# A change to a kernel

A Trainium2 kernel in Tile for eight cores. Each change is traced through the code before it is run; then its result is given, and at the end why.

## The inputs

From the reference program:

~~~python
D_MODEL = 1024
BATCH = 1
SEQ = 256
DEPTH = 1
MIX_WIDTH = D_MODEL
HEAD_DIM = 64
ATTN_WIDTH = MIX_WIDTH // 2
N_ATTN_HEADS = ATTN_WIDTH // HEAD_DIM
CONV_WIDTH = MIX_WIDTH - ATTN_WIDTH
CONV_GROUPS = 8
CONV_KERNEL = 31
MOBA_BLOCK = 256
MOBA_TOPK = 3
Q_CHUNK = 32
N_BUCKETS = 32
MAX_DISTANCE = 1024
FFN_HIDDEN = 2816
FFN_CONV = 3
EPS = 1e-6
NEG = -1e30
kernel_name = "hymba_moba_conformer_convffn_adaln"
_drawn_inputs = setup_float32
def setup_float32(seed: int = 0) -> dict:
    key = jax.random.key(0)
    ks = jax.random.split(key, 20)
    D, F = D_MODEL, FFN_HIDDEN
    n_in = 3 * ATTN_WIDTH + 2 * CONV_WIDTH
    nrm = jax.random.normal
    f32 = jnp.float32
    return {
        "x": nrm(ks[0], (BATCH, SEQ, D), f32),
        "c": nrm(ks[1], (BATCH, D), f32),
        "rel_bias": 0.5 * nrm(ks[2], (N_ATTN_HEADS, N_BUCKETS), f32),
        "ada_w": 0.5 * D ** -0.5 * nrm(ks[3], (DEPTH, D, 6 * D), f32),
        "ada_b": 0.02 * nrm(ks[4], (DEPTH, 6 * D), f32),
        "norm1_g": 1.0 + 0.05 * nrm(ks[5], (DEPTH, D), f32),
        "w_in": D ** -0.5 * nrm(ks[6], (DEPTH, D, n_in), f32),
        "q_norm_g": 1.0 + 0.05 * nrm(ks[7], (DEPTH, HEAD_DIM), f32),
        "k_norm_g": 1.0 + 0.05 * nrm(ks[8], (DEPTH, HEAD_DIM), f32),
        "conv_dw_w": CONV_KERNEL ** -0.5 * nrm(ks[9], (DEPTH, CONV_KERNEL, CONV_WIDTH), f32),
        "conv_dw_b": 0.02 * nrm(ks[10], (DEPTH, CONV_WIDTH), f32),
        "conv_norm_g": 1.0 + 0.05 * nrm(ks[11], (DEPTH, CONV_WIDTH), f32),
        "conv_norm_b": 0.02 * nrm(ks[12], (DEPTH, CONV_WIDTH), f32),
        "w_out": MIX_WIDTH ** -0.5 * nrm(ks[13], (DEPTH, MIX_WIDTH, D), f32),
        "norm2_g": 1.0 + 0.05 * nrm(ks[14], (DEPTH, D), f32),
        "w_up": D ** -0.5 * nrm(ks[15], (DEPTH, D, 2 * F), f32),
        "ffn_dw_w": FFN_CONV ** -0.5 * nrm(ks[16], (DEPTH, FFN_CONV, 2 * F), f32),
        "ffn_dw_b": 0.02 * nrm(ks[17], (DEPTH, 2 * F), f32),
        "w_down": F ** -0.5 * nrm(ks[18], (DEPTH, F, D), f32),
    }
def setup_float32(seed=0):
    import zlib
    import numpy as np
    out = dict(_drawn_inputs(seed))
    spreads = {}
    factors = {'rel_bias': 2.933,
     'ada_b': 2.775,
     'norm1_g': 6.585,
     'q_norm_g': 8.0,
     'k_norm_g': 8.0,
     'conv_dw_b': 8.0,
     'conv_norm_g': 7.189,
     'conv_norm_b': 29.733,
     'norm2_g': 3.757,
     'ffn_dw_b': 8.0}
    for name, (base, spread) in spreads.items():
        noise = np.random.default_rng([zlib.crc32(name.encode()), seed]).standard_normal(out[name].shape)
        drawn = base * np.exp(spread * noise) if base else spread * noise
        out[name] = __import__('jax').numpy.asarray(drawn.astype(out[name].dtype))
    for name, factor in factors.items():
        out[name] = (out[name] * factor).astype(out[name].dtype)
    return out
def setup_inputs():
    return {k: jnp.asarray(v).astype(jnp.bfloat16) for k, v in setup_float32(0).items()}
~~~

## The kernel

This version passes the check below.

~~~python
import numpy as np
import concourse.bass as bass
from concourse import mybir
AF = mybir.ActivationFunctionType
ALU = mybir.AluOpType
AX = mybir.AxisListType
BF = mybir.dt.bfloat16
FH = mybir.dt.float16
F32 = mybir.dt.float32
ALL8 = ("core_a", "core_b", "hbm")
BUCKET_STARTS = [0, 1, 2, 3, 4, 5, 6, 7, 8, 9, 10, 11, 12, 13, 14, 15, 16, 21, 27, 35, 46, 59, 77, 99, 128, 166, 216]
EPS = 1e-6
def input_shard_spec():
    return {
        "c": (None, ALL8),
        "rel_bias": (ALL8, None),
        "ada_w": (None, ALL8, None),
        "conv_dw_w": (None, None, ALL8),
        "conv_dw_b": (None, ALL8),
        "conv_norm_g": (None, ALL8),
        "conv_norm_b": (None, ALL8),
        "w_out": (None, None, ALL8),
        "w_down": (None, None, ALL8),
    }
def _onehot():
    import ml_dtypes
    oh = np.zeros((33, 384), np.float32)
    starts = np.array(BUCKET_STARTS)
    for j in range(384):
        d = j - 127
        oh[int(np.searchsorted(starts, d, side="right")) - 1 if d >= 0 else 32, j] = 1.0
    return oh.astype(ml_dtypes.bfloat16)
def _eye():
    import ml_dtypes
    return np.eye(128, dtype=np.float32).astype(ml_dtypes.bfloat16)
def kernel(tc, ins, outs):
    nc = tc.nc
    out = outs[0]
    V, S, G, T, SP = nc.vector, nc.scalar, nc.gpsimd, nc.tensor, nc.sync
    pid = SP.partition_id()
    oh_dram = nc.inline_tensor(_onehot(), name="t5_onehot")
    rank_dram = nc.inline_tensor(np.repeat(np.eye(8, dtype=np.float32)[:, None, :], 128, axis=1), name="rank_onehot")
    eye_dram = nc.inline_tensor(_eye(), name="eye128")
    ET = mybir.EngineType
    with tc.sbuf_pool(name="sb", bufs=1) as sb, tc.psum_pool(name="ps", bufs=1) as pp, tc.tile_pool(name="dr", bufs=1, space=bass.MemoryType.DRAM) as dr:
        with tc.manual_schedule(engines={ET.PE, ET.Activation, ET.DVE, ET.Pool, ET.SP}):
            body(tc, ins, out, V, S, G, T, SP, pid, sb, pp, dr, oh_dram, rank_dram, eye_dram)
def body(tc, ins, out, V, S, G, T, SP, pid, sb, pp, dr, oh_dram, rank_dram, eye_dram):
    def st(shape, dt, name):
        return sb.tile(shape, dt, name=name)
    def mm(name):
        return pp.tile([128, 512], F32, name=name, tag="mm", bufs=6)
    def sm(name):
        return pp.tile([128, 512], F32, name=name, tag="sm", bufs=2)
    def after(inst, *earlier):
        for e in earlier:
            tc.add_manual_dep(inst.ins, e.ins.name, mybir.DependencyInfo(mybir.DependencyClass.Sync, mybir.DependencyReason.DATA), reason="order")
        return inst
    c_t = st([128, 1], BF, "c_t")
    ada = st([128, 6144], BF, "ada")
    x_t = st([128, 2, 1024], BF, "x_t")
    eyeb = st([128, 128], BF, "eyeb")
    win = st([128, 8, 5, 64], BF, "win")
    stg1 = st([56, 128], BF, "stg1")
    stgA = st([16, 128], BF, "stgA")
    stgB = st([128, 128], BF, "stgB")
    stg3 = st([128, 736], BF, "stg3")
    oh = st([33, 384], BF, "oh")
    relc = st([33, 1], BF, "relc")
    rk = st([128, 8], F32, "rk")
    xo = st([128, 2, 128], BF, "xo")
    wout = st([128, 8, 128], BF, "wout")
    wupf = st([128, 5664], BF, "wup")
    wup = wupf[:, 0:5632].rearrange("p (k j n) -> p k j n", k=8, j=2)
    wdn = st([128, 3, 8, 128], BF, "wdn")
    m1s = st([128, 16], F32, "m1s")
    m1r = st([128, 8, 16], F32, "m1r")
    m2s = st([128, 32], F32, "m2s")
    m2r = st([128, 8, 32], F32, "m2r")
    ys = st([128, 256], BF, "ys")
    yr = st([128, 8, 256], BF, "yr")
    zs = st([128, 256], BF, "zs")
    zr = st([128, 8, 256], BF, "zr")
    qs = st([128, 2], F32, "qs")
    qr = st([128, 8, 2], F32, "qr")
    PT = ((0, 128), (128, 128))
    hr = [[st([128, (8, 8, 6)[i], 128], BF, f"hr{a}{i}") for i in range(3)] for a in range(2)]
    fs = [st([128, 128], BF, f"fs{a}") for a in range(2)]
    fr = [st([128, 8, 128], BF, f"fr{a}") for a in range(2)]
    onef = st([128, 384], FH, "onef")
    V.memset(onef[:], 1.0)
    V.memset(relc[32:33, :], -1e30)
    V.memset(stgA[0:1, 0:64], 0.0)
    V.memset(stgB[:], 0.0)
    V.memset(stg3[:], 0.0)
    SP.dma_start(out=ada[:, 0:1024], in_=ins["ada_w"][0, :, 0:1024])
    S.dma_start(out=c_t[:], in_=ins["c"][0].rearrange("(p o) -> p o", o=1))
    SP.dma_start(out=x_t[:, 0, :], in_=ins["x"][0, 0:128, :])
    SP.dma_start(out=ada[:, 1024:2048], in_=ins["ada_w"][0, :, 1024:2048])
    S.preload_act_table_set("natural_log_exp_and_others")
    S.dma_start(out=stg1[0:48, :], in_=ins["ada_b"][0].rearrange("(r f) -> r f", f=128))
    S.dma_start(out=x_t[:, 1, 0:768], in_=ins["x"][0, 128:256, 0:768])
    SP.dma_start(out=x_t[:, 1, 768:1024], in_=ins["x"][0, 128:256, 768:1024])
    S.dma_start(out=eyeb[:], in_=eye_dram[:])
    wi = ins["w_in"][0].rearrange("(k p) (j n) -> p k j n", p=128, j=5)[:, :, :, bass.ds(pid * 64, 64)]
    SP.dma_start(out=win[:, :, 2, :], in_=wi[:, :, 1, :])
    G.dma_start(out=stg1[48:56, :], in_=ins["norm1_g"][0].rearrange("(r f) -> r f", f=128))
    G.dma_start(out=relc[0:32, :], in_=ins["rel_bias"][0].rearrange("(p o) -> p o", o=1))
    G.dma_start(out=stgA[0:1, 64:128], in_=ins["conv_dw_w"][0, 0:1, :])
    G.dma_start(out=stgA[1:16, :].rearrange("s (two c) -> s two c", two=2), in_=ins["conv_dw_w"][0, 1:31, :].rearrange("(s two) c -> s two c", two=2))
    G.dma_start(out=oh[:], in_=oh_dram[:])
    fpar = st([128, 6, 4], F32, "fpar")
    mhalf = st([128, 2], F32, "mhalf")
    G.memset(fpar[:], 0.0)
    G.memset(mhalf[:], -0.5)
    o64 = st([128, 128], BF, "o64")
    csq = st([128, 256], BF, "csq")
    qk = st([128, 2, 256], FH, "qk")
    keK = st([128, 256], BF, "keK")
    keQ = st([128, 256], BF, "keQ")
    cvb = st([128, 1], FH, "cvb")
    v_t = st([128, 2, 128], BF, "v_t")
    yn = st([128, 2, 128], BF, "yn")
    cw = st([128, 16, 128], FH, "cw")
    bd = st([128, 128], BF, "bd")
    oneb = st([128, 128], BF, "oneb")
    ok1 = st([128, 1], BF, "ok1")
    epst = st([128, 1], F32, "epst")
    ainp = st([128, 288], FH, "ainp")
    V.memset(epst[:], EPS)
    V.memset(oneb[:], 1.0)
    V.memset(o64[:], 1.0 / 64)
    V.memset(csq[0:64, :], 0.0)
    V.memset(qk[64:128, :, :], 0.0)
    V.memset(cvb[0:64, :], 0.0)
    V.memset(v_t[:, :, 64:128], 1.0)
    V.memset(yn[:, :, 64:128], 0.0)
    V.memset(cw[:, :, 0:64], 0.0)
    V.memset(ok1[:], 1.0 / 1024)
    V.memset(keK[64:128, :], 0.0)
    V.memset(keQ[0:64, :], 0.0)
    V.memset(ainp[:, 0:32], 0.0)
    G.memset(wupf[:, 5632:5664], 0.0)
    V.memset(bd[:], 0.0)
    V.memset(bd[0:64, 0:64], 1.0 / 64)
    V.memset(bd[64:128, 64:128], 1.0 / 64)
    def warm(n, w=256, p=None):
        p = mm("warm") if p is None else p
        for _ in range(n):
            T.matmul(p[:, 0:w], lhsT=onef[:, 0:128], rhs=onef[:, 0:w], start=True, stop=True)
    with tc.collective(
        replica_groups=[list(range(8))],
        shared_outs=[m1r[:], m2r[:], yr[:], zr[:], qr[:], *[t[:] for h in hr for t in h], *[t[:] for t in fr]],
        sems=20,
    ) as cc:
        sems = cc.sems
        def send(dst, src, i):
            n = cc.remote_dma_broadcast_einops(dst, src, remote_sem=sems[i], repeat="R p f -> S p R f")
            cc.wait_inc(sems[i], n, acquire=[dst])
        ce = st([128, 1], F32, "ce")
        cs = st([128, 1], FH, "cs")
        S.activation(ce[:], c_t[:], AF.Exp, scale=-1.0)
        V.tensor_scalar(out=ce[:], in0=ce[:], scalar1=1.0, scalar2=None, op0=ALU.add)
        V.reciprocal(ce[:], ce[:])
        V.tensor_tensor(out=cs[:], in0=c_t[:], in1=ce[:], op=ALU.mult)
        par = st([128, 56], F32, "par")
        hpA = st([128, 16], BF, "hpA")
        cenf = st([128, 128], FH, "cenf")
        cen = cenf[:, 64:128]
        G.memset(cenf[:, 0:64], 0.0)
        G.dma_start(out=stgB[0:1, 64:128], in_=ins["q_norm_g"][:])
        G.dma_start(out=stgB[1:2, 0:64], in_=ins["k_norm_g"][:])
        G.dma_start(out=stgB[2:3, 64:128], in_=ins["conv_dw_b"][:])
        G.dma_start(out=stgB[3:4, 64:128], in_=ins["conv_norm_g"][:])
        psm = sm("psm")
        warm(16)
        for i in range(16):
            if i == 8:
                warm(1)
            psml = T.matmul(psm[:, i:i + 1], lhsT=ada[:, i * 128:(i + 1) * 128], rhs=cs[:], start=True, stop=True)
        sq = st([128, 2, 512], BF, "sq")
        sv = st([128, 2, 512], BF, "sv")
        ss = st([128, 2, 3], F32, "ss")
        rxs = st([128, 3], F32, "rxs")
        rx = st([128, 2], F32, "rx")
        dgx = st([128, 2, 128], FH, "dgx")
        def sqa(a, lo, n, c):
            S.activation(sq[:, a, 0:n], x_t[:, a, lo:lo + n], AF.Square, accum_out=ss[:, 0, c:c + 1])
        def sqv(a, lo, n, c):
            return V.scalar_tensor_tensor(out=sv[:, a, 0:n], in0=x_t[:, a, lo:lo + n], scalar=1.0, in1=x_t[:, a, lo:lo + n], op0=ALU.mult, op1=ALU.mult, accum_out=ss[:, 1, c:c + 1])
        sqa(0, 0, 512, 0)
        sqv(0, 512, 512, 0)
        V.tensor_scalar(out=rxs[:, 0:1], in0=ss[:, 1, 0:1], scalar1=1024 * EPS, scalar2=None, op0=ALU.add)
        S.activation(rx[:, 0:1], ss[:, 0, 0:1], AF.Ln, bias=rxs[:, 0:1])
        S.activation(rx[:, 0:1], rx[:, 0:1], AF.Exp, scale=-0.5)
        m1 = V.tensor_copy(m1s[:], psm[:, 0:16])
        send(m1r[:], m1s[:], 0)
        G.dma_start(out=stgB[5:13, :], in_=ins["norm2_g"][0].rearrange("(r f) -> r f", f=128))
        G.dma_start(out=stgB[4:5, 64:128], in_=ins["conv_norm_b"][:])
        sqa(1, 0, 288, 1)
        sqv(1, 288, 480, 1)
        sqa(1, 768, 256, 2)
        V.scalar_tensor_tensor(out=rxs[:, 1:2], in0=ss[:, 0, 1:2], scalar=1024 * EPS, in1=ss[:, 1, 1:2], op0=ALU.add, op1=ALU.add)
        S.activation(rx[:, 1:2], ss[:, 0, 2:3], AF.Ln, bias=rxs[:, 1:2])
        S.activation(rx[:, 1:2], rx[:, 1:2], AF.Exp, scale=-0.5)
        after(SP.dma_start(out=win[:, :, 3, :], in_=wi[:, :, 4, :]), psml)
        SP.dma_start(out=win[:, :, 0, :], in_=wi[:, :, 3, :])
        SP.dma_start(out=win[:, 0:4, 1, :], in_=wi[:, 0:4, 0, :])
        SP.dma_start(out=win[:, 4:8, 1, :], in_=wi[:, 4:8, 0, :])
        SP.dma_start(out=rk[:], in_=rank_dram[bass.ds(pid, 1), :, :].rearrange("o p f -> p (o f)"))
        ps1 = sm("ps1")
        T.matmul(ps1[:, 64:80], lhsT=stgA[:], rhs=eyeb[0:16, 0:16], start=True, stop=True)
        T.matmul(ps1[:, 0:56], lhsT=stg1[:], rhs=eyeb[0:56, 0:56], start=True, stop=True)
        ps4 = mm("ps4")
        T.matmul(ps4[:, 0:384], lhsT=relc[:, 0:1].broadcast_to([33, 128]), rhs=oh[:], start=True, stop=True)
        warm(4)
        def mkdgx(a):
            V.tensor_scalar(out=dgx[:, a, :], in0=eyeb[:], scalar1=rx[:, a:a + 1], scalar2=32.0, op0=ALU.mult, op1=ALU.mult)
        mkdgx(0)
        V.tensor_copy(par[:], ps1[:, 0:56])
        mod = st([128, 48], F32, "mod")
        s1 = st([128, 8], F32, "s1")
        V.tensor_reduce(out=mod[:, 0:16], in_=m1r[:].rearrange("p r c -> p c r"), op=ALU.add, axis=AX.X)
        V.tensor_tensor(out=mod[:, 0:16], in0=mod[:, 0:16], in1=par[:, 0:16], op=ALU.add)
        V.scalar_tensor_tensor(out=s1[:], in0=mod[:, 8:16], scalar=1.0, in1=par[:, 48:56], op0=ALU.add, op1=ALU.mult)
        mkdgx(1)
        for h in range(2):
            V.tensor_scalar(out=cen[h * 64:(h + 1) * 64, :], in0=eyeb[h * 64:(h + 1) * 64, h * 64:(h + 1) * 64], scalar1=-1.0 / 64, scalar2=None, op0=ALU.add)
        V.tensor_copy(hpA[:], ps1[:, 64:80])
        tb = st([128, 384], BF, "tb")
        S.activation(tb[:], ps4[:, 0:384], AF.Copy)
        tdr = dr.tile([128 * 384], BF, name="tdr")
        SP.dma_start(out=tdr[:].rearrange("(p f) -> p f", f=384), in_=tb[:])
        SP.dma_start(out=win[:, :, 4, :], in_=wi[:, :, 2, :])
        G.tensor_tensor(out=cw[:, :, 64:128], in0=cen.rearrange("p (o b) -> p o b", o=1).broadcast_to([128, 16, 64]), in1=hpA[:].rearrange("p (a o) -> p a o", o=1).broadcast_to([128, 16, 64]), op=ALU.mult)
        pst = [mm(f"pst{g}") for g in range(4)]
        KO = (2, 0, 3, 1, 6, 4, 7, 5)
        for a in range(2):
            for k in (2, 3, 0, 1, 6, 7, 4, 5):
                T.matmul(pst[k // 2][:, (k % 2) * 256 + a * 128:(k % 2) * 256 + (a + 1) * 128], lhsT=x_t[:, a, k * 128:(k + 1) * 128], rhs=dgx[:, a, :], start=True, stop=True)
        xn = st([128, 8, 256], FH, "xn")
        for k in KO:
            src = pst[k // 2][:, (k % 2) * 256:(k % 2 + 1) * 256]
            if k // 2 % 2 == 0:
                V.scalar_tensor_tensor(out=xn[:, k, :], in0=src, scalar=s1[:, k:k + 1], in1=mod[:, k:k + 1].broadcast_to([128, 256]), op0=ALU.mult, op1=ALU.add)
            else:
                S.activation(xn[:, k, :], src, AF.Identity, scale=s1[:, k:k + 1], bias=mod[:, k:k + 1])
        SP.dma_start(out=ada[:, 2048:3072], in_=ins["ada_w"][0, :, 2048:3072])
        SP.dma_start(out=ada[:, 3072:4096], in_=ins["ada_w"][0, :, 3072:4096])
        SP.dma_start(out=stg3[0:3, 0:704].rearrange("k (j n) -> k j n", j=2), in_=ins["ffn_dw_w"][0].rearrange("k (j n) -> k j n", j=2)[:, :, bass.ds(pid * 352, 352)])
        SP.dma_start(out=stg3[3:4, 0:704].rearrange("k (j n) -> k j n", j=2), in_=ins["ffn_dw_b"][:].rearrange("k (j n) -> k j n", j=2)[:, :, bass.ds(pid * 352, 352)])
        biasT = st([128, 256], BF, "biasT")
        SP.dma_start(out=biasT[:], in_=tdr[127:127 + 128 * 383].rearrange("(p f) -> p f", f=383)[:, 0:256])
        SP.dma_start(out=ada[:, 4096:6144], in_=ins["ada_w"][0, :, 4096:6144])
        wo = ins["w_out"][0]
        SP.dma_start(out=wout[0:64, :, :].rearrange("p q n -> p (q n)"), in_=wo[0:512, :].rearrange("(p q) n -> p (q n)", q=8))
        SP.dma_start(out=wout[64:128, :, :].rearrange("p q n -> p (q n)"), in_=wo[512:1024, :].rearrange("(p q) n -> p (q n)", q=8))
        wu = ins["w_up"][0].rearrange("(k p) (j n) -> p k j n", p=128, j=2)[:, :, :, bass.ds(pid * 352, 352)]
        SP.dma_start(out=xo[:], in_=ins["x"][0].rearrange("(a p) d -> p a d", p=128)[:, :, bass.ds(pid * 128, 128)])
        SP.dma_start(out=wup[:, :, 1, :], in_=wu[:, :, 1, :])
        psK, psQ = mm("psK"), mm("psQ")
        def proj(ps, lo, ks):
            for k in ks:
                T.matmul(ps[:, 0:256], lhsT=win[:, k, lo:lo + 2, :].rearrange("p a b -> p (a b)"), rhs=xn[:, k, :], start=(k == KO[0]), stop=(k == KO[7]))
        rke = st([128, 256], F32, "rke")
        e1 = st([64, 256], F32, "e1")
        H0, H1 = slice(0, 128), slice(128, 256)
        psS, psT = mm("psS"), mm("psT")
        psC = [mm("psC0"), mm("psC1")]
        hpB = st([128, 13], F32, "hpB")
        ps2 = sm("ps2")
        pm = sm("pm")
        gq = st([128, 1], F32, "gq")
        cbb = st([128, 1], F32, "cbb")
        MI = (128, 128, 96)
        proj(psK, 2, KO[0:4])
        proj(psQ, 0, KO[0:2])
        proj(psK, 2, KO[4:6])
        proj(psQ, 0, KO[2:4])
        proj(psK, 2, KO[6:8])
        proj(psQ, 0, KO[4:6])
        T.matmul(ps2[:, 0:13], lhsT=stgB[:], rhs=eyeb[:, 0:13], start=True, stop=True)
        V.tensor_copy(hpB[:], ps2[:, 0:13])
        S.activation(e1[:], psK[64:128, 0:256], AF.Exp, scale=-1.0)
        S.activation(keK[0:64, :], psK[0:64, 0:256], AF.Square)
        for h in (H0, H1):
            V.tensor_scalar(out=e1[:, h], in0=e1[:, h], scalar1=1e30, scalar2=1.0, op0=ALU.min, op1=ALU.add)
        V.tensor_scalar(out=gq[64:128, :], in0=hpB[64:128, 0:1], scalar1=0.125, scalar2=None, op0=ALU.mult)
        V.tensor_copy(cvb[64:128, :], hpB[64:128, 2:3])
        proj(psQ, 0, KO[6:8])
        T.matmul(pm[:, 0:256], lhsT=bd[:], rhs=keK[:], start=True, stop=False)
        S.activation(keQ[64:128, :], psQ[64:128, 0:256], AF.Square)
        S.activation(e1[:, H0], e1[:, H0], AF.Ln)
        S.activation(e1[:, H0], e1[:, H0], AF.Exp, scale=-1.0)
        V.reciprocal(e1[:, H1], e1[:, H1])
        for a in range(2):
            for k in range(8):
                T.matmul(psC[1][:, 128 + a * 64:128 + (a + 1) * 64], lhsT=xn[:, k, a * 128:(a + 1) * 128], rhs=win[:, k, 4, :], start=(k == 0), stop=(k == 7))
            if a == 0:
                T.matmul(pm[:, 0:256], lhsT=bd[:], rhs=keQ[:], start=False, stop=True)
        def mod2(js):
            for i in js:
                d = 32 + (i if i < 8 else i + 16 if i < 16 else i - 8)
                T.matmul(ps2[:, d:d + 1], lhsT=ada[:, 2048 + i * 128:2048 + (i + 1) * 128], rhs=cs[:], start=True, stop=True)
        S.activation(rke[:], pm[:, 0:256], AF.Ln, bias=epst[:])
        S.activation(rke[:], rke[:], AF.Exp, scale=-0.5)
        S.activation(v_t[:, :, 0:64], psC[1][:, 128:256].rearrange("p (a b) -> p a b", a=2), AF.Copy)
        def gated(t):
            V.tensor_tensor(out=ainp[64:128, 30 + t:158 + t], in0=psQ[0:64, t:t + 128], in1=e1[:, t:t + 128], op=ALU.mult)
            V.tensor_tensor(out=ainp[0:64, 31 + t:159 + t], in0=psQ[0:64, t:t + 128], in1=e1[:, t:t + 128], op=ALU.mult)
        mod2(range(16))
        T.matmul(psS[:, 0:128], lhsT=biasT[:, 0:128], rhs=eyeb[:], start=True, stop=False)
        T.matmul(psS[:, 128:256], lhsT=biasT[:, 128:256], rhs=eyeb[:], start=False, stop=False)
        T.matmul(psS[:, 256:384], lhsT=biasT[:, 0:128], rhs=eyeb[:], start=False, stop=False)
        T.matmul(psT[:, 0:256], lhsT=eyeb[:], rhs=biasT[:, 0:256], start=True, stop=False)
        T.matmul(psT[:, 256:384], lhsT=eyeb[:], rhs=biasT[:, 0:128], start=False, stop=False)
        gated(0)
        V.scalar_tensor_tensor(out=qk[0:64, 0, :], in0=psK[0:64, 0:256], scalar=hpB[0:64, 1:2], in1=rke[0:64, :], op0=ALU.mult, op1=ALU.mult)
        V.scalar_tensor_tensor(out=qk[0:64, 1, :], in0=psQ[64:128, 0:256], scalar=gq[64:128, :], in1=rke[64:128, :], op0=ALU.mult, op1=ALU.mult)
        gated(128)
        def conv(h, js):
            for j in js:
                T.matmul(psC[h][:, 0:128], lhsT=cw[:, j, :], rhs=ainp[:, 2 * j + h * 128:2 * j + h * 128 + 128], start=(j == 0), stop=(j == 15))
        conv(0, range(8))
        T.matmul(ps2[:, 16:17], lhsT=cenf[:], rhs=cvb[:], start=True, stop=True)
        V.tensor_copy(cbb[64:128, :], ps2[64:128, 16:17])
        conv(0, range(8, 12))
        T.matmul(psS[:, 0:128], lhsT=qk[:, 1, 0:128], rhs=qk[:, 0, 0:128], start=False, stop=False)
        T.matmul(psS[:, 128:384], lhsT=qk[:, 1, 128:256], rhs=qk[:, 0, :], start=False, stop=True)
        T.matmul(psT[:, 0:256], lhsT=qk[:, 0, 0:128], rhs=qk[:, 1, :], start=False, stop=False)
        T.matmul(psT[:, 256:384], lhsT=qk[:, 0, 128:256], rhs=qk[:, 1, 128:256], start=False, stop=False)
        conv(0, range(12, 16))
        conv(1, range(8))
        for j in range(2):
            for i in range(3):
                T.matmul(ps2[:, 64 + (j * 3 + i) * 4:64 + (j * 3 + i + 1) * 4], lhsT=stg3[:, j * 352 + i * 128:j * 352 + (i + 1) * 128], rhs=eyeb[:, 0:4], start=True, stop=True)
        mod2(range(16, 24))
        nm = st([128, 2], F32, "nm")
        dn = st([128, 2, 128], BF, "dn")
        cz = st([128, 256], F32, "cz")
        zc = st([128, 256], F32, "zc")
        pv = sm("pv")
        pT = st([128, 384], BF, "pT")
        rv = st([128, 2], F32, "rv")
        rvh = st([128, 2], FH, "rvh")
        V.tensor_reduce(out=nm[:, 0:1], in_=psS[:, 0:128], op=ALU.max, axis=AX.X, negate=True)
        S.activation(dn[:, 0, :], eyeb[:], AF.Copy, scale=nm[:, 0:1])
        V.tensor_reduce(out=nm[:, 1:2], in_=psS[:, 128:384], op=ALU.max, axis=AX.X, negate=True)
        V.tensor_scalar(out=dn[:, 1, :], in0=eyeb[:], scalar1=nm[:, 1:2], scalar2=None, op0=ALU.mult)
        S.activation(csq[64:128, H0], psC[0][64:128, 0:128], AF.Square, bias=cbb[64:128, :])
        T.matmul(psT[:, 0:256], lhsT=oneb[:], rhs=dn[:].rearrange("p a b -> p (a b)"), start=False, stop=False)
        T.matmul(psT[:, 256:384], lhsT=oneb[:], rhs=dn[:, 1, :], start=False, stop=True)
        mod2(range(24, 32))
        T.matmul(pv[:, 0:1], lhsT=csq[:, H0], rhs=o64[:, 0:1], start=True, stop=True)
        conv(1, range(8, 16))
        pte = S.activation(pT[:], psT[:, 0:384], AF.Exp)
        S.preload_act_table_set("silu_and_others")
        gjunk = st([128, 4, 8], F32, "gjunk")
        gpar = st([128, 4], F32, "gpar")
        for c, (src, lo, add) in enumerate(((par, 16, 0.0), (par, 32, 1.0), (par, 40, 0.0), (hpB, 5, 0.0))):
            gj = V.scalar_tensor_tensor(out=gjunk[:, c, :], in0=src[:, lo:lo + 8], scalar=add, in1=rk[:], op0=ALU.add, op1=ALU.mult, accum_out=gpar[:, c:c + 1])
        V.tensor_scalar(out=zc[64:128, H0], in0=psC[0][64:128, 0:128], scalar1=cbb[64:128, :], scalar2=None, op0=ALU.add)
        m2c = V.tensor_copy(m2s[:], ps2[:, 32:64])
        send(m2r[:], m2s[:], 3)
        after(SP.dma_start(out=wup[:, 0:3, 0, :], in_=wu[:, 0:3, 0, :]), m2c)
        SP.dma_start(out=wup[:, 3:5, 0, :], in_=wu[:, 3:5, 0, :])
        def rvar(h, src):
            V.tensor_scalar(out=rv[:, h:h + 1], in0=src, scalar1=EPS, scalar2=None, op0=ALU.add)
            G.tensor_tensor(out=rvh[:, h:h + 1], in0=rv[:, h:h + 1], in1=mhalf[:, 0:1], op=ALU.pow)
        def rmul(h):
            T.matmul(pv[:, 128 + h * 128:256 + h * 128], lhsT=rvh[:, h:h + 1].broadcast_to([128, 128]), rhs=eyeb[:], start=True, stop=True)
        rvar(0, pv[:, 0:1])
        for i in range(3):
            V.tensor_copy(fpar[0:MI[i], i:6:3, :], ps2[0:MI[i], 64:88].rearrange("p (j c) -> p j c", c=4)[:, i:6:3, :])
        fdg = st([128, 6, 3, 128], BF, "fdg")
        def mkfdg(j):
            G.tensor_tensor(out=fdg[:, j, :, :], in0=eyeb[:].rearrange("p (o b) -> p o b", o=1).broadcast_to([128, 3, 128]), in1=fpar[:, j, 0:3].rearrange("p (a o) -> p a o", o=1).broadcast_to([128, 3, 128]), op=ALU.mult)
        V.tensor_scalar(out=zc[64:128, H1], in0=psC[1][64:128, 0:128], scalar1=cbb[64:128, :], scalar2=None, op0=ALU.add)
        psY, psL = mm("psY"), mm("psL")
        T.matmul(psY[:, 0:65], lhsT=pT[:, 0:128], rhs=v_t[:, 0, 0:65], start=True, stop=True)
        T.matmul(psY[:, 65:130], lhsT=pT[:, 128:256], rhs=v_t[:, 0, 0:65], start=True, stop=False)
        T.matmul(psY[:, 65:130], lhsT=pT[:, 256:384], rhs=v_t[:, 1, 0:65], start=False, stop=True)
        rmul(0)
        warm(2)
        rl = st([128, 2], F32, "rl")
        V.reciprocal(rl[:], psY[:, 0:130].rearrange("p (a c) -> p a c", a=2)[:, :, 64])
        V.tensor_tensor(out=csq[64:128, H1], in0=zc[64:128, H1], in1=zc[64:128, H1], op=ALU.mult)
        psx = mm("psx")
        T.matmul(psx[:, 256:257], lhsT=csq[:, H1], rhs=o64[:, 0:1], start=True, stop=True)
        V.tensor_tensor(out=yn[:, :, 0:64], in0=psY[:, 0:130].rearrange("p (a c) -> p a c", a=2)[:, :, 0:64], in1=rl[:].rearrange("p (a o) -> p a o", o=1).broadcast_to([128, 2, 64]), op=ALU.mult)
        V.tensor_tensor(out=cz[64:128, H0], in0=pv[64:128, 128:256], in1=zc[64:128, H0], op=ALU.mult)
        msh = st([128, 8], F32, "msh")
        sh2 = st([128, 8], FH, "sh2")
        for a in range(2):
            T.matmul(psL[:, a * 128:(a + 1) * 128], lhsT=yn[:, a, :], rhs=eyeb[:], start=True, stop=True)
        rvar(1, psx[:, 256:257])
        for a in range(2):
            T.matmul(psx[:, a * 128:(a + 1) * 128], lhsT=xo[:, a, :], rhs=eyeb[:], start=True, stop=True)
        psB = sm("psB")
        nB = st([128, 6], F32, "nB")
        G.memset(nB[:], 0.0)
        def shift(j, ks=range(8)):
            for k in ks:
                for i in (range(3) if k < 7 else (2, 1, 0)):
                    m = MI[i]
                    T.matmul(psB[0:m, j * 3 + i:j * 3 + i + 1], lhsT=wup[:, k, j, i * 128:i * 128 + m], rhs=sh2[:, k:k + 1], start=(k == 0 and i == 0), stop=(k == 7 and i == 0))
        warm(3)
        rmul(1)
        def ysend(half, lo, n, i):
            rows = slice(half * 64, half * 64 + 64)
            k = cc.remote_dma_broadcast_einops(yr[rows, :, lo:lo + n], ys[rows, lo:lo + n], remote_sem=sems[i], repeat="R (p q) f -> S (R p) q f", sizes={"q": 8})
            cc.wait_inc(sems[i], k, acquire=[yr[rows, :, lo:lo + n]])
        silu0 = S.activation(ys[64:128, 0:96], cz[64:128, 0:96], AF.Silu, scale=hpB[64:128, 3:4], bias=hpB[64:128, 4:5])
        ysend(1, 0, 96, 2)
        xoT = st([128, 256], F32, "xoT")
        S.activation(xoT[:], psx[:, 0:256], AF.Copy)
        V.tensor_copy(ys[0:64, :], psL[0:64, 0:256])
        V.tensor_reduce(out=msh[:], in_=m2r[:, :, 24:32].rearrange("p r c -> p c r"), op=ALU.add, axis=AX.X)
        ysend(0, 0, 96, 1)
        ysend(0, 96, 160, 18)
        V.tensor_tensor(out=sh2[:], in0=msh[:], in1=par[:, 24:32], op=ALU.add)
        shift(1, range(8))
        shift(0, range(2))
        V.tensor_tensor(out=cz[64:128, H1], in0=pv[64:128, 256:384], in1=zc[64:128, H1], op=ALU.mult)
        V.tensor_reduce(out=mod[:, 16:40], in_=m2r[:, :, 0:24].rearrange("p r c -> p c r"), op=ALU.add, axis=AX.X)
        gown = st([128, 3], F32, "gown")
        gacc = st([128, 3], F32, "gacc")
        gs = st([128, 1], F32, "gs")
        def pick(c):
            V.scalar_tensor_tensor(out=gjunk[:, c, :], in0=mod[:, 16 + c * 8:24 + c * 8], scalar=1.0, in1=rk[:], op0=ALU.mult, op1=ALU.mult, accum_out=gacc[:, c:c + 1])
        pick(0)
        pick(1)
        for lo, n, i in ((96, 96, 14), (192, 64, 19)):
            sil = S.activation(ys[64:128, lo:lo + n], cz[64:128, lo:lo + n], AF.Silu, scale=hpB[64:128, 3:4], bias=hpB[64:128, 4:5])
            ysend(1, lo, n, i)
            if lo == 96:
                after(SP.dma_start(out=wup[:, 5:7, 0, :], in_=wu[:, 5:7, 0, :]), sil)
                SP.dma_start(out=wup[:, 7:8, 0, :], in_=wu[:, 7:8, 0, :])
        mkfdg(4)
        V.scalar_tensor_tensor(out=gown[:, 1:2], in0=gacc[:, 1:2], scalar=gpar[:, 1:2], in1=gpar[:, 3:4], op0=ALU.add, op1=ALU.mult)
        V.tensor_tensor(out=gown[:, 0:1], in0=gacc[:, 0:1], in1=gpar[:, 0:1], op=ALU.add)
        pick(2)
        xs = st([128, 256], F32, "xs")
        V.tensor_scalar(out=xs[:, 0:64], in0=psx[:, 0:64], scalar1=gown[:, 1:2], scalar2=None, op0=ALU.mult)
        V.tensor_tensor(out=gs[:], in0=gown[:, 0:1], in1=gown[:, 1:2], op=ALU.mult)
        V.tensor_tensor(out=gown[:, 2:3], in0=gacc[:, 2:3], in1=gpar[:, 2:3], op=ALU.add)
        S.activation(xs[:, 64:256], psx[:, 64:256], AF.Copy, scale=gown[:, 1:2])
        dg2 = st([128, 128], FH, "dg2")
        g2r = st([128, 128], F32, "g2r")
        x2T = st([128, 2, 128], FH, "x2T")
        def zsend(lo, n, i):
            send(zr[:, :, lo:lo + n], zs[:, lo:lo + n], i)
        OC = ((0, 64), (64, 32), (96, 96), (192, 64))
        psO = [None] * 4
        x2f = st([128, 256], F32, "x2f")
        for c, (lo, n) in enumerate(OC):
            psO[c] = mm(f"psO{c}")
            for r in range(8):
                T.matmul(psO[c][:, 0:n], lhsT=wout[:, r, :], rhs=yr[:, r, lo:lo + n], start=(r == 0), stop=(r == 7))
            if c == 1:
                shift(0, range(2, 5))
                V.scalar_tensor_tensor(out=zs[:, 0:64], in0=psO[0][:, 0:64], scalar=gs[:], in1=xs[:, 0:64], op0=ALU.mult, op1=ALU.add)
                zsend(0, 64, 4)
                V.tensor_scalar(out=dg2[:], in0=eyeb[:], scalar1=gown[:, 2:3], scalar2=None, op0=ALU.mult)
        def zstep(c, lo, n):
            o = lo - OC[c][0]
            V.scalar_tensor_tensor(out=zs[:, lo:lo + n], in0=psO[c][:, o:o + n], scalar=gs[:], in1=xs[:, lo:lo + n], op0=ALU.mult, op1=ALU.add)
        def xstep(c):
            lo, n = OC[c]
            V.scalar_tensor_tensor(out=x2f[:, lo:lo + n], in0=psO[c][:, 0:n], scalar=gown[:, 0:1], in1=xoT[:, lo:lo + n], op0=ALU.mult, op1=ALU.add)
        mkfdg(5)
        mkfdg(3)
        zstep(1, 64, 32)
        for c in range(4):
            xstep(c)
        zstep(2, 96, 32)
        zsend(64, 64, 10)
        zstep(2, 128, 64)
        zstep(3, 192, 64)
        x2h = st([128, 256], FH, "x2h")
        sq2 = st([128, 256], BF, "sq2")
        for lo, n in ((0, 192), (192, 64)):
            S.activation(sq2[:, lo:lo + n], x2f[:, lo:lo + n], AF.Square)
        pg = mm("pg")
        T.matmul(pg[:, 0:128], lhsT=onef[:, 0:128], rhs=dg2[:], start=True, stop=True)
        S.activation(g2r[:], pg[:, 0:128], AF.Copy)
        shift(0, range(5, 8))
        rbc = st([128, 256], F32, "rbc")
        hid = [[st([128, PT[a][1]], BF, f"hid{a}{i}") for i in range(3)] for a in range(2)]
        sg = [[st([128, PT[a][1]], BF, f"sg{a}{i}") for i in range(3)] for a in range(2)]
        psU, pd = {}, {}
        G3, U3 = [(1, i) for i in range(3)], [(0, i) for i in range(3)]
        order = [U3[0], G3[0], U3[1], G3[1], U3[2], G3[2]]
        ut = [[st([128, PT[a][1]], F32, f"ut{a}{i}") for i in range(6)] for a in range(2)]
        uw = [[st([128, 2, PT[a][1]], F32, f"uw{a}{i}") for i in range(6)] for a in range(2)]
        def pu(a, j, i):
            if (a, i) not in psU:
                psU[a, i] = mm(f"pu{a}{i}")
            return psU[a, i][:, j * 128:(j + 1) * 128]
        def up(a, j, i, lo=None, n=None, ks=range(8)):
            if lo is None:
                lo, n = (PT[a], (64, 64))[a == 0]
            o = lo - PT[a][0]
            p = pu(a, j, i)
            for k in ks:
                w0 = k * 704 + j * 352 + i * 128
                T.matmul(p[:, o:o + n], lhsT=wupf[:, w0:w0 + 128], rhs=zr[:, k, lo:lo + n], start=(k == 0), stop=(k == 7))
        def scale2(a, i):
            m = MI[i]
            lo, n = PT[a]
            V.tensor_tensor(out=hb[0:m, i:6:3, 2 + lo:2 + lo + n], in0=psU[a, i][0:m, 0:256].rearrange("p (j n) -> p j n", j=2), in1=rbc[0:m, lo:lo + n].rearrange("p (o n) -> p o n", o=1).broadcast_to([m, 2, n]), op=ALU.mult)
        def scale(a, j, i):
            m, jj = MI[i], j * 3 + i
            lo, n = PT[a]
            V.tensor_tensor(out=hb[0:m, jj, 2 + lo:2 + lo + n], in0=pu(a, j, i)[0:m, 0:n], in1=rbc[0:m, lo:lo + n], op=ALU.mult)
        pcs = {}
        def conv(a, j, i):
            m, jj = MI[i], j * 3 + i
            lo, n = PT[a]
            pc = pcs[a, j, i] = (mm, sm)[j](f"pc{a}{jj}")
            for k in range(3):
                T.matmul(pc[:, 0:n], lhsT=fdg[0:m, jj, k, :], rhs=hb[0:m, jj, k + lo:k + lo + n], start=(k == 0), stop=(k == 2))
        def silu(a, i):
            m, jj = MI[i], 3 + i
            src = pcs[a, 1, i][0:m, 0:PT[a][1]] if (a, 1, i) in pcs else ut[a][jj][0:m, :]
            S.activation(sg[a][i][0:m, :], src, AF.Silu, bias=bp[0:m, jj:jj + 1])
        def fuse(a, i):
            m = MI[i]
            V.scalar_tensor_tensor(out=hid[a][i][0:m, :], in0=pcs[a, 0, i][0:m, 0:PT[a][1]], scalar=bp[0:m, i:i + 1], in1=sg[a][i][0:m, :], op0=ALU.add, op1=ALU.mult)
        def tap(a, i, k):
            m = MI[i % 3]
            lo, n = PT[a]
            dst = ut[a][i][0:m, :] if k == 2 else uw[a][i][0:m, k, :]
            S.activation(dst, hb[0:m, i, k + lo:k + lo + n], AF.Identity, scale=fpar[0:m, i, k:k + 1], **({"bias": bp[0:m, i:i + 1]} if k == 2 and i < 3 else {}))
        def stt(a, i, k):
            m = MI[i % 3]
            lo, n = PT[a]
            t = ut[a][i][0:m, :]
            V.scalar_tensor_tensor(out=t, in0=hb[0:m, i, k + lo:k + lo + n], scalar=fpar[0:m, i, k:k + 1], in1=t, op0=ALU.mult, op1=ALU.add)
        def ptap(a, i, k):
            m = MI[i % 3]
            lo, n = PT[a]
            G.tensor_scalar(out=uw[a][i][0:m, k, :], in0=hb[0:m, i, k + lo:k + lo + n], scalar1=fpar[0:m, i, k:k + 1], scalar2=None, op0=ALU.mult)
        def tadd(a, i, k):
            m = MI[i % 3]
            V.tensor_tensor(out=ut[a][i][0:m, :], in0=ut[a][i][0:m, :], in1=uw[a][i][0:m, k, :], op=ALU.add)
        def tsum(a, i, k):
            m = MI[i % 3]
            G.tensor_tensor(out=ut[a][i][0:m, :], in0=ut[a][i][0:m, :], in1=uw[a][i][0:m, k, :], op=ALU.add)
        def gate(a, i):
            m = MI[i]
            V.tensor_tensor(out=hid[a][i][0:m, :], in0=ut[a][i][0:m, :], in1=sg[a][i][0:m, :], op=ALU.mult)
        def ship(a, i):
            s = (6, 7, 8, 9, 11, 12)[a * 3 + i]
            n = cc.remote_dma_broadcast_einops(hr[a][i][:], hid[a][i][0:MI[i], :], remote_sem=sems[s], repeat="R (p q) f -> S (R p) q f", sizes={"p": 16})
            cc.wait_inc(sems[s], n, acquire=[hr[a][i][:]])
        dn_seen = [0, 0]
        def down(a, i, lo=0, hi=8):
            rs = range(lo, min(hi, (8, 8, 6)[i]))
            parts = ((0, 128),) if a == 0 else ((0, 64), (64, 64))
            for c, n in parts:
                if (a, c) not in pd:
                    pd[a, c] = mm(f"pd{a}{c}")
                for x, r in enumerate(rs):
                    T.matmul(pd[a, c][:, 0:n], lhsT=hr[a][i][:, r, :], rhs=wdn[:, i, r, c:c + n], start=(dn_seen[a] + x == 0), stop=(dn_seen[a] + x == 21))
            dn_seen[a] += len(rs)
        for j, i in order[:3]:
            up(0, j, i, 0, 64)
        psr = sm("psr")
        for a in range(2):
            T.matmul(psr[:, a:a + 1], lhsT=sq2[:, a * 128:(a + 1) * 128], rhs=ok1[:], start=True, stop=True)
        for j, i in order[3:]:
            up(0, j, i, 0, 64)
        qsl = V.tensor_scalar(out=qs[:], in0=psr[:, 0:2], scalar1=EPS / 8, scalar2=None, op0=ALU.add)
        send(qr[:], qs[:], 5)
        zsend(128, 128, 13)
        mkfdg(2)
        V.tensor_copy(x2h[:], x2f[:])
        for i in range(3):
            q = (8, 8, 6)[i]
            ld = SP.dma_start(out=wdn[:, i, 0:q, :].rearrange("p q n -> p (q n)"), in_=ins["w_down"][0].rearrange("(r h) n -> r h n", h=352)[:, i * 128:i * 128 + q * 16, :].rearrange("r (p q) n -> r p (q n)", q=q))
            if i == 0:
                after(ld, qsl)
        for i in range(3):
            V.tensor_scalar(out=nB[0:MI[i], i:6:3], in0=psB[0:MI[i], i:6:3], scalar1=-1.0, scalar2=None, op0=ALU.mult)
        hb = st([128, 6, 258], BF, "hb")
        for h in range(2):
            V.tensor_copy(hb[:, :, h], nB[:])
        wsum = st([128, 6], F32, "wsum")
        bp = st([128, 6], F32, "bp")
        V.tensor_reduce(out=wsum[:], in_=fpar[:, :, 0:3], op=ALU.add, axis=AX.X)
        r2 = st([128, 2], F32, "r2")
        r2r = V.tensor_reduce(out=r2[:], in_=qr[:].rearrange("p r c -> p c r"), op=ALU.add, axis=AX.X)
        V.tensor_tensor(out=bp[:], in0=wsum[:], in1=nB[:], op=ALU.mult)
        V.tensor_tensor(out=bp[:], in0=fpar[:, :, 3], in1=bp[:], op=ALU.subtract)
        r2h = st([128, 2], FH, "r2h")
        for a in range(2):
            G.tensor_tensor(out=r2h[:, a:a + 1], in0=r2[:, a:a + 1], in1=mhalf[:, a:a + 1], op=ALU.pow)
        for j, i in order[2:4] + order[:2]:
            up(0, j, i, 64, 64)
        pq = [sm("pq0"), sm("pq1")]
        def bcast(a):
            T.matmul(pq[a][:, 0:128], lhsT=r2h[:, a:a + 1].broadcast_to([128, 128]), rhs=eyeb[:], start=True, stop=True)
            S.activation(rbc[:, a * 128:(a + 1) * 128], pq[a][:, 0:128], AF.Copy)
        def resid():
            px = pcs["px"] = sm("px")
            for a in range(2):
                T.matmul(px[:, a * 128:(a + 1) * 128], lhsT=x2h[:, a * 128:(a + 1) * 128], rhs=eyeb[:], start=True, stop=True)
        def resid2():
            S.activation(x2T[:], pcs["px"][:, 0:256].rearrange("p (a b) -> p a b", a=2), AF.Copy)
        bcast(0)
        plan = (
            (up, 1, 1, 0), (scale2, 0, 1), (scale2, 0, 0), (bcast, 1), (tap, 0, 1, 2), (up, 1, 0, 0),
            (tap, 0, 0, 1), (conv, 0, 1, 1), (tap, 0, 0, 2), (scale, 1, 1, 0), (stt, 0, 1, 1), (scale, 1, 0, 0),
            (ptap, 0, 0, 0), (up, 0, 1, 2), (silu, 0, 1), (tsum, 0, 0, 1), (stt, 0, 1, 0), (up, 0, 0, 2),
            (tsum, 0, 0, 0), (conv, 0, 1, 0), (tap, 1, 0, 2), (scale2, 0, 2), (silu, 0, 0), (up, 1, 1, 1),
            (gate, 0, 1), (conv, 1, 1, 0), (up, 1, 0, 1), (silu, 1, 0), (conv, 0, 1, 2), (silu, 0, 2),
            (stt, 1, 0, 1), (gate, 0, 0), (stt, 1, 0, 0), (conv, 0, 0, 2), (scale, 1, 0, 1), (gate, 1, 0),
            (fuse, 0, 2), (up, 1, 0, 2), (scale, 1, 1, 1), (ship, 0, 1), (up, 1, 1, 2), (tap, 1, 1, 2),
            (stt, 1, 1, 1), (conv, 1, 1, 1), (down, 0, 1, 0, 4), (down, 0, 1, 4, 8), (silu, 1, 1), (scale, 1, 1, 2),
            (stt, 1, 1, 0), (ship, 0, 0), (scale, 1, 0, 2), (ship, 0, 2), (gate, 1, 1), (conv, 1, 1, 2),
            (resid,), (conv, 1, 0, 2), (down, 0, 2, 3, 6), (down, 0, 0, 0, 4), (silu, 1, 2), (ship, 1, 0),
            (down, 0, 0, 4, 8), (down, 0, 2, 0, 3), (down, 1, 0, 4, 8), (down, 1, 0, 0, 4), (ship, 1, 1), (down, 1, 1, 4, 8),
            (fuse, 1, 2), (ship, 1, 2), (resid2,), (down, 1, 1, 0, 4), (down, 1, 2, 0, 8),
        )
        for f, *args in plan:
            f(*args)
        fm = [st([128, 128], FH, f"fm{a}") for a in range(2)]
        def fmul(a, c, n):
            V.tensor_tensor(out=fm[a][:, c:c + n], in0=pd[a, c][:, 0:n], in1=g2r[:, c:c + n], op=ALU.mult)
        def fadd(a, c, n, i):
            r = V.tensor_tensor(out=fs[a][:, c:c + n], in0=fm[a][:, c:c + n], in1=x2T[:, a, c:c + n], op=ALU.add)
            send(fr[a][:, :, c:c + n], fs[a][:, c:c + n], i)
            return r
        fmul(0, 0, 128)
        fadd(0, 0, 128, 15)
        fmul(1, 0, 64)
        fadd(1, 0, 64, 16)
        fmul(1, 64, 64)
        last = fadd(1, 64, 64, 17)
        for a in range(2):
            after(SP.dma_start(out=out[0, a * 128:(a + 1) * 128, :], in_=fr[a][:].rearrange("p r f -> p (r f)")), last)
~~~

## The check

Each version is built for the chip and then run in the instruction-level simulator with its race detector on. The run must end, and the outputs must be finite and agree with the reference within bounds. A version can fail by a data race, a semaphore race, a deadlock, NaN or inf, wrong values, a read of memory that it has not written, or a refusal by the build. The simulator fills memory that was never written with NaN and refuses most reads of bytes that still belong to an earlier tile. Tile gives a tile its slot at its first write; tiles of one tag take their slots in the order in which the code first writes them, while other ready work may be reordered; a deadlock over slots is found when the kernel is built. The race detector takes semaphore waits and drains, with what follows from them, as order. Queue order serves between TensorE's matmuls and transposes, except in the row-tile case below; on another engine it does not order a compute instruction's write after an earlier compute instruction's read, whatever the distance. It also counts as data races, when nothing orders them, two engines on one PSUM bank and 32-partition quadrant, reads included; two matmuls from different row tiles of one tiling mode into one bank and quadrant; and two Pool instructions in which different Q7 cores both read or both write the same 16 partitions, the cores being counted from each operand's start partition. A wait on an engine's compute instruction covers its earlier compute instructions. Most reads of SBUF or PSUM bytes last written under another tensor's name are refused, padding included.

## Change 1, to the kernel above

~~~diff
--- before.py
+++ after.py
@@ -414,36 +414,35 @@
         ysend(1, 0, 96, 2)
         xoT = st([128, 256], F32, "xoT")
         S.activation(xoT[:], psx[:, 0:256], AF.Copy)
-        V.tensor_copy(ys[0:64, :], psL[0:64, 0:256])
-        V.tensor_reduce(out=msh[:], in_=m2r[:, :, 24:32].rearrange("p r c -> p c r"), op=ALU.add, axis=AX.X)
-        ysend(0, 0, 96, 1)
-        ysend(0, 96, 160, 18)
-        V.tensor_tensor(out=sh2[:], in0=msh[:], in1=par[:, 24:32], op=ALU.add)
-        shift(1, range(8))
-        shift(0, range(2))
-        V.tensor_tensor(out=cz[64:128, H1], in0=pv[64:128, 256:384], in1=zc[64:128, H1], op=ALU.mult)
-        V.tensor_reduce(out=mod[:, 16:40], in_=m2r[:, :, 0:24].rearrange("p r c -> p c r"), op=ALU.add, axis=AX.X)
         gown = st([128, 3], F32, "gown")
         gacc = st([128, 3], F32, "gacc")
         gs = st([128, 1], F32, "gs")
         def pick(c):
             V.scalar_tensor_tensor(out=gjunk[:, c, :], in0=mod[:, 16 + c * 8:24 + c * 8], scalar=1.0, in1=rk[:], op0=ALU.mult, op1=ALU.mult, accum_out=gacc[:, c:c + 1])
+        V.tensor_reduce(out=mod[:, 16:40], in_=m2r[:, :, 0:24].rearrange("p r c -> p c r"), op=ALU.add, axis=AX.X)
+        ysc = V.tensor_copy(ys[0:64, :], psL[0:64, 0:256])
+        V.tensor_reduce(out=msh[:], in_=m2r[:, :, 24:32].rearrange("p r c -> p c r"), op=ALU.add, axis=AX.X)
+        ysend(0, 0, 96, 1)
+        ysend(0, 96, 160, 18)
         pick(0)
         pick(1)
+        V.tensor_tensor(out=sh2[:], in0=msh[:], in1=par[:, 24:32], op=ALU.add)
+        V.scalar_tensor_tensor(out=gown[:, 1:2], in0=gacc[:, 1:2], scalar=gpar[:, 1:2], in1=gpar[:, 3:4], op0=ALU.add, op1=ALU.mult)
+        V.tensor_tensor(out=gown[:, 0:1], in0=gacc[:, 0:1], in1=gpar[:, 0:1], op=ALU.add)
+        pick(2)
+        czi = V.tensor_tensor(out=cz[64:128, H1], in0=pv[64:128, 256:384], in1=zc[64:128, H1], op=ALU.mult)
+        V.tensor_tensor(out=gs[:], in0=gown[:, 0:1], in1=gown[:, 1:2], op=ALU.mult)
+        V.tensor_tensor(out=gown[:, 2:3], in0=gacc[:, 2:3], in1=gpar[:, 2:3], op=ALU.add)
+        shift(1, range(7))
+        after(SP.dma_start(out=wup[:, 5:6, 0, :], in_=wu[:, 5:6, 0, :]), ysc)
+        after(SP.dma_start(out=wup[:, 6:7, 0, :], in_=wu[:, 6:7, 0, :]), czi)
         for lo, n, i in ((96, 96, 14), (192, 64, 19)):
             sil = S.activation(ys[64:128, lo:lo + n], cz[64:128, lo:lo + n], AF.Silu, scale=hpB[64:128, 3:4], bias=hpB[64:128, 4:5])
             ysend(1, lo, n, i)
-            if lo == 96:
-                after(SP.dma_start(out=wup[:, 5:7, 0, :], in_=wu[:, 5:7, 0, :]), sil)
-                SP.dma_start(out=wup[:, 7:8, 0, :], in_=wu[:, 7:8, 0, :])
+        after(SP.dma_start(out=wup[:, 7:8, 0, :], in_=wu[:, 7:8, 0, :]), sil)
         mkfdg(4)
-        V.scalar_tensor_tensor(out=gown[:, 1:2], in0=gacc[:, 1:2], scalar=gpar[:, 1:2], in1=gpar[:, 3:4], op0=ALU.add, op1=ALU.mult)
-        V.tensor_tensor(out=gown[:, 0:1], in0=gacc[:, 0:1], in1=gpar[:, 0:1], op=ALU.add)
-        pick(2)
         xs = st([128, 256], F32, "xs")
         V.tensor_scalar(out=xs[:, 0:64], in0=psx[:, 0:64], scalar1=gown[:, 1:2], scalar2=None, op0=ALU.mult)
-        V.tensor_tensor(out=gs[:], in0=gown[:, 0:1], in1=gown[:, 1:2], op=ALU.mult)
-        V.tensor_tensor(out=gown[:, 2:3], in0=gacc[:, 2:3], in1=gpar[:, 2:3], op=ALU.add)
         S.activation(xs[:, 64:256], psx[:, 64:256], AF.Copy, scale=gown[:, 1:2])
         dg2 = st([128, 128], FH, "dg2")
         g2r = st([128, 128], F32, "g2r")
@@ -458,7 +457,8 @@
             for r in range(8):
                 T.matmul(psO[c][:, 0:n], lhsT=wout[:, r, :], rhs=yr[:, r, lo:lo + n], start=(r == 0), stop=(r == 7))
             if c == 1:
-                shift(0, range(2, 5))
+                shift(1, range(7, 8))
+                shift(0, range(4))
                 V.scalar_tensor_tensor(out=zs[:, 0:64], in0=psO[0][:, 0:64], scalar=gs[:], in1=xs[:, 0:64], op0=ALU.mult, op1=ALU.add)
                 zsend(0, 64, 4)
                 V.tensor_scalar(out=dg2[:], in0=eyeb[:], scalar1=gown[:, 2:3], scalar2=None, op0=ALU.mult)
@@ -484,7 +484,8 @@
         pg = mm("pg")
         T.matmul(pg[:, 0:128], lhsT=onef[:, 0:128], rhs=dg2[:], start=True, stop=True)
         S.activation(g2r[:], pg[:, 0:128], AF.Copy)
-        shift(0, range(5, 8))
+        warm(4)
+        shift(0, range(4, 8))
         rbc = st([128, 256], F32, "rbc")
         hid = [[st([128, PT[a][1]], BF, f"hid{a}{i}") for i in range(3)] for a in range(2)]
         sg = [[st([128, PT[a][1]], BF, f"sg{a}{i}") for i in range(3)] for a in range(2)]
~~~

### Trace

1. The hunks in order.
 - Hunk 1: DVE order changes. The `mod[:, 16:40]` reduce now precedes the `ys[0:64]` copy (`ysc`). `sh2`, the `gown` columns, `pick(2)`, `gs` and the H1 half of `cz` (`czi`) are resequenced.
 - Hunk 1, PE: `shift(1, range(8))` becomes `shift(1, range(7))`, and `shift(0, range(2))` leaves this place. Bank: `psB`.
 - Hunk 1, SP: `wup` k=5, 6 and 7 of j=0 come by three DMAs, tied to `ysc`, `czi` and the last `sil`.
 - Hunk 2: after `psO1`, `shift(1, range(7, 8))` and `shift(0, range(4))` replace `shift(0, range(2, 5))`.
 - Hunk 3: `warm(4)` is added (new tile of tag `mm`), and `shift(0, range(4, 8))` replaces `range(5, 8)`.

2. DVE order, reads against writes. The first reader of `m2r` is now the `mod[:, 16:40]` reduce, not the `msh` reduce. The bytes come from `send(m2r[:], m2s[:], 3)`, whose `wait_inc(..., acquire=[m2r[:]])` stands earlier and covers all of `m2r`. `mod[:, 16:40]` is first read by `pick(0)`, two DVE ops after the reduce. `pick` is defined above that call, and `gacc`, `gown` and `gs` are named before use.
 - `pick(0)` writes `gacc[:, 0:1]` and `pick(1)` writes `gacc[:, 1:2]`; both stand before `gown[:, 1:2]` and `gown[:, 0:1]`, which read them.
 - `pick(2)` writes `gacc[:, 2:3]`, then `gown[:, 2:3]` reads it.
 - `gs` reads `gown` columns 0 and 1 after both are written.
 - `sh2` reads `msh` after its reduce and `par[:, 24:32]`, written long before.
 The Trainium skill's VectorE page warns that the pipeline drain does not make a same-engine read-after-write safe, so program order alone would not close `gown` to `gs`. These are all tile accesses, whose RAW edges get semaphores, and no critical section encloses them. This closes.

3. Does a cross-core cycle arise, since `ysc` now queues behind an op that waits for `m2r`? `m2r` on each core is filled by every peer's `send(m2r[:], m2s[:], 3)`. That send needs `m2c`, which reads `ps2[:, 32:64]`, filled by `mod2`, which needs local `ada` and `cs`. Nothing there needs `ys` or `yr`. The order of sends is unchanged: sems 3, 2, 1, 18, 14, 19, 4. Each index is used once with its own acquire slice, so no wait can be met by another increment. No cycle; `ysc` is only later.

4. `czi` moves behind the first two `gown` ops. It reads `pv[64:128, 256:384]`, written by `rmul(1)` before any `shift`, and `zc` H1. The two silus read `cz[64:128, 96:192]` and `cz[64:128, 192:256]`. Column 96 to 127 belongs to H0, written earlier, and 128 to 255 to `czi`, which still precedes both silus. `pv` shares tag `sm` with `psB`; the next `sm` tile is `psr`, first written after all of this, so `pv` may be released after `czi`. This closes.

5. The `psB` accumulation. `start` is true only at `k == 0 and i == 0`. The PSUM page of the Trainium skill states that such a matmul clears the bits of the whole 2 KiB bank on the quadrants written. Does `shift(0)` now start while group j=1 is open?
 - `shift(1, range(7))`: k=0, i=0 goes to column 3 with M=128 and clears all four quadrants. Columns 4 and 5 find clear bits and overwrite. Middle trip k=3 adds to columns 3, 4, 5. Last trip k=6 adds.
 - Between come `psO0` and `psO1`, which are other tiles of tag `mm` and so other banks.
 - `shift(1, range(7, 8))`: k=7 in the order 2, 1, 0 adds to columns 5, 4, 3, with stop at i=0.
 - `shift(0, range(4))`: k=0, i=0 clears the bits and writes column 0. The data of columns 3 to 5 stay, and no later matmul adds to them.
 - `shift(0, range(4, 8))` adds k=4 to 7 with stop at k=7, i=0.
 The order of the two shifts in hunk 2 is what matters: j=1 finishes first. Each j covers k=0..7 once. `nB` reads `psB` on DVE later, with MI rows only (96 for i=2), so unwritten rows are not read. The values are complete.

6. Operands of the shifts. `shift(0, range(4))` reads `wup[:, 0..3, 0, :]`, from the DMAs over k 0:3 and 3:5. `shift(0, range(4, 8))` reads k=4 (3:5), 5 (5:6), 6 (6:7) and 7 (7:8). The ranges 0:3, 3:5, 5:6, 6:7, 7:8 cover all eight without overlap. `up` with i=2 reads 32 columns past each 352; those lie in loaded chunks or in the memset `wupf[:, 5632:5664]`. All writers stand before readers, so the RAW edges exist.

7. Can the SP queue lock? It holds: `wup` 5:6 on `ysc`, 6:7 on `czi`, 7:8 on the last `sil`. `ysc` needs `psL` and, by DVE order, `m2r`. `czi` needs `rmul(1)`, which on PE stands before `shift(1)`. The last `sil` needs `czi`. None of these needs `wup` k=5..7 of j=0: the first PE reader is `shift(0, range(4, 8))`, after `pg`. The queue that issues remote DMAs is not printed; even were it SP, the `ysend`s of 1 and 18 precede these DMAs, those of 14 and 19 stand between 6:7 and 7:8, and they wait only on the silus. `ysc` and `czi` are instruction objects as `m2c` and `last` are in other `after` calls, and `sil` after the loop is the lo=192 one. No cycle.

8. PE order. `psO[0]` waits for `yr`, which waits for peers' `ysend`s. PE work before it is `shift(1, range(7))`, needing `sh2` from `m2r` and `wup` j=1, whose DMA has no manual wait. The peers' `ysend`s need `ysc` and the silus, none behind `psO`. `shift(1, range(7, 8))` also needs j=1 only. This closes.

9. `warm(4)` and the slots of `mm`, six. First-write order near it: `psY`, warm, `psx`, `psL`, warm, `psO0`..`psO3`, `pg`, warm(4), `pu00`, ... At warm(4), `psO0`..`psO3` and `pg` may hold five. `psY`, `psL` and `psx` have their last readers (`yn`, `ysc`, the S write of `xs`) above, so the sixth is obtainable without a later instruction. Nothing reads the warm tile; it is released behind its four matmuls. `pu00` then finds that slot or a `psO` one, whose readers `zstep` and `xstep` precede in the code. Later tiles meet the same number of live slots. The matmuls write `[128, 256]` fp32, 1 KiB of a 2 KiB bank, with `onef` written at the start. Operands are full-height, so no second row tile.

10. PSUM bank conflicts. `psx` is read by V (`rvar(1, ...)`), S (`xoT`), V (`xs[:, 0:64]`) and S (`xs[:, 64:256]`) in unchanged order. `psL` is read by V only, `pv` by V after PE. Different engines on one tile's bank are serialized, as before and after the move. `psB` sees PE only until `nB`. No new pair.

11. Weighing. No SBUF tile is added. The riskiest new access is `shift(0, range(4))` opening its group in the `psB` bank of j=1; the preceding `shift(1, range(7, 8))` closes it by finishing that group first. The next is the extra `mm` tile, closed by having no reader. No fault was found; the forecast is a pass, with a small remainder for slot handling by the builder.

Verdict before the run: it passes the check (chance of passing: 90 in 100).

### Result

The version passed the check.

## Why change 1 passed

A near version read memory that it had not written, or went out of bounds:

~~~text
concourse.bass_interp.WorkerFailure: Worker process crashed during simulation: 2 (exit code 1), 3 (exit code 1), 4 (exit code 1), 5 (exit code 1), 6 (exit code 1), 7 (exit code 1)
Worker 2 raised RuntimeError: Attempt to read data for sbuf tensor gacc_569 (id: 96) accessed memory that's uninitialized
(The other workers' errors are in this exception's `raised`, and on stderr.)
~~~

From that version to this one:

~~~diff
--- before.py
+++ after.py
@@ -425,13 +425,14 @@
         ysend(0, 0, 96, 1)
         ysend(0, 96, 160, 18)
+        pick(0)
+        pick(1)
         V.tensor_tensor(out=sh2[:], in0=msh[:], in1=par[:, 24:32], op=ALU.add)
         V.scalar_tensor_tensor(out=gown[:, 1:2], in0=gacc[:, 1:2], scalar=gpar[:, 1:2], in1=gpar[:, 3:4], op0=ALU.add, op1=ALU.mult)
         V.tensor_tensor(out=gown[:, 0:1], in0=gacc[:, 0:1], in1=gpar[:, 0:1], op=ALU.add)
+        pick(2)
         czi = V.tensor_tensor(out=cz[64:128, H1], in0=pv[64:128, 256:384], in1=zc[64:128, H1], op=ALU.mult)
         V.tensor_tensor(out=gs[:], in0=gown[:, 0:1], in1=gown[:, 1:2], op=ALU.mult)
         V.tensor_tensor(out=gown[:, 2:3], in0=gacc[:, 2:3], in1=gpar[:, 2:3], op=ALU.add)
         shift(1, range(7))
-        pick(0)
-        pick(1)
         after(SP.dma_start(out=wup[:, 5:6, 0, :], in_=wu[:, 5:6, 0, :]), ysc)
         after(SP.dma_start(out=wup[:, 6:7, 0, :], in_=wu[:, 6:7, 0, :]), czi)
@@ -441,5 +442,4 @@
         after(SP.dma_start(out=wup[:, 7:8, 0, :], in_=wu[:, 7:8, 0, :]), sil)
         mkfdg(4)
-        pick(2)
         xs = st([128, 256], F32, "xs")
         V.tensor_scalar(out=xs[:, 0:64], in0=psx[:, 0:64], scalar1=gown[:, 1:2], scalar2=None, op0=ALU.mult)
~~~

The easiest place to break was the order of the `pick` calls against their readers. `pick(c)` is the only writer of `gacc[:, c:c + 1]`, through `accum_out`. The `gown[:, 1:2]` op reads `gacc[:, 1:2]`, the `gown[:, 0:1]` op reads `gacc[:, 0:1]`, and the `gown[:, 2:3]` op reads `gacc[:, 2:3]`. Here `pick(0)` and `pick(1)` stand before the first two readers and `pick(2)` before the third, while the reduce into `mod[:, 16:40]` stands ahead of all three.

In the near version `pick(0)` and `pick(1)` came after `shift(1, range(7))`, and `pick(2)` after `mkfdg(4)`, so every `gown` op read `gacc` before any write. The message names `gacc_569` as uninitialized. It does not name the instruction; likely it is the `gown[:, 1:2]` op, the first reader in DVE order. Tile derives a dependency from the accesses as traced: a read coded ahead of its writer is not made to wait for that write. The deciding rule, that a version can fail by a read of memory that it has not written, comes from the check and the message.

The other risk was `psB`. The PSUM page says a `first_mm` matmul clears the written bits of the whole bank on its quadrants. `shift(1, range(7, 8))` ends the j=1 group before `shift(0, range(4))` opens the other.

On a chip. No chip run of this version is shown, and a pass in the simulator leaves that open.

The trace in hindsight. The forecast was right. Step 2 decided it: it matched each `gacc` column's `pick` with its `gown` reader, which is exactly where the near version failed. Step 5 closed the other real risk, the second `start` in the `psB` bank.

Step 9's list of first writes stands: `warm(2)` follows `psY`, `warm(3)` follows `psL`, and `order` begins with `(0, 0)`, whose tile is `pu00`. Step 2 has one miscount, "two DVE ops after the reduce": the `ysc` copy and the `msh` reduce stand between, so `pick(0)` is the third DVE op after it. Nothing rests on that number.

The pass settles the slot doubt left in step 11. Step 7's remark on the remote-DMA queue left open which queue it is and argued from the printed order of the `ysend`s and the SP DMAs.

To carry over. When DVE ops are reordered around a helper that writes through `accum_out`, pair each column the helper writes with its first reader in code order; when PSUM groups sharing a bank are split, check that one group's last matmul precedes the other's `start`.
